# A change to a kernel

A Trainium2 kernel in Tile for eight cores. Each change is traced through the code before it is run; then its result is given, and at the end why.

## The inputs

From the reference program:

~~~python
D_MODEL = 1024
BATCH = 1
SEQ = 2048
DEPTH = 1
HEAD_DIM = 64
A_Q_HEADS = 8
A_KV_HEADS = 2
A_GROUP = A_Q_HEADS // A_KV_HEADS
B_HEADS = 4
B_V_DIM = 2 * HEAD_DIM
A_Q = A_Q_HEADS * HEAD_DIM
A_KV = A_KV_HEADS * HEAD_DIM
B_QK = B_HEADS * 2 * HEAD_DIM
B_V = B_HEADS * B_V_DIM
MIX_WIDTH = A_Q + B_V
IN_WIDTH = A_Q + 2 * A_KV + 2 * B_QK + B_V
D_FF = 4 * D_MODEL
GRID_W = 64
ROPE_THETA = 10000.0
REL_BUCKETS = 32
REL_MAX_DIST = 128
Q_BLOCK = 128
EPS = 1e-6
kernel_name = "hymba_style_gqa_diffattn_encoder_layer"
_drawn_inputs = setup_float32
def setup_float32(seed: int = 0) -> dict:
    key = jax.random.key(0)
    ks = jax.random.split(key, 20)
    f32 = jnp.float32
    nrm = lambda k, shape, s: jax.random.normal(k, shape, f32) * s
    return {
        "x": nrm(ks[0], (BATCH, SEQ, D_MODEL), 1.0),
        "attn_norm_g": 1.0 + nrm(ks[1], (DEPTH, D_MODEL), 0.05),
        "w_in": nrm(ks[2], (DEPTH, D_MODEL, IN_WIDTH), D_MODEL ** -0.5),
        "a_q_norm_g": 1.0 + nrm(ks[3], (DEPTH, HEAD_DIM), 0.05),
        "a_k_norm_g": 1.0 + nrm(ks[4], (DEPTH, HEAD_DIM), 0.05),
        "b_q_norm_g": 1.0 + nrm(ks[5], (DEPTH, HEAD_DIM), 0.05),
        "b_k_norm_g": 1.0 + nrm(ks[6], (DEPTH, HEAD_DIM), 0.05),
        "lambda_q1": nrm(ks[7], (DEPTH, HEAD_DIM), 0.1),
        "lambda_k1": nrm(ks[8], (DEPTH, HEAD_DIM), 0.1),
        "lambda_q2": nrm(ks[9], (DEPTH, HEAD_DIM), 0.1),
        "lambda_k2": nrm(ks[10], (DEPTH, HEAD_DIM), 0.1),
        "b_subln_g": 1.0 + nrm(ks[11], (DEPTH, B_V_DIM), 0.05),
        "rel_bias": nrm(ks[12], (REL_BUCKETS, B_HEADS), 0.5),
        "w_out": nrm(ks[13], (DEPTH, MIX_WIDTH, D_MODEL), MIX_WIDTH ** -0.5),
        "mlp_norm_g": 1.0 + nrm(ks[14], (DEPTH, D_MODEL), 0.05),
        "w_up": nrm(ks[15], (DEPTH, D_MODEL, D_FF), D_MODEL ** -0.5),
        "w_down": nrm(ks[16], (DEPTH, D_FF, D_MODEL), D_FF ** -0.5),
    }
def setup_float32(seed=0):
    import zlib
    import numpy as np
    out = dict(_drawn_inputs(seed))
    spreads = {}
    factors = {'a_q_norm_g': 8.0,
     'a_k_norm_g': 8.0,
     'lambda_k1': 23.44,
     'lambda_q2': 31.866,
     'lambda_k2': 53.156,
     'lambda_q1': 8.0}
    for name, (base, spread) in spreads.items():
        noise = np.random.default_rng([zlib.crc32(name.encode()), seed]).standard_normal(out[name].shape)
        drawn = base * np.exp(spread * noise) if base else spread * noise
        out[name] = __import__('jax').numpy.asarray(drawn.astype(out[name].dtype))
    for name, factor in factors.items():
        out[name] = (out[name] * factor).astype(out[name].dtype)
    return out
def setup_inputs():
    return {k: jnp.asarray(v).astype(jnp.bfloat16) for k, v in setup_float32(0).items()}
~~~

## The kernel

This version passes the check below. Parts that the changes do not touch are left out, as marked.

~~~python
import math
from contextlib import ExitStack
import numpy as np
import ml_dtypes
import concourse.bass as bass
from concourse import mybir
F32 = mybir.dt.float32
BF = mybir.dt.bfloat16
FH = mybir.dt.float16
ACT = mybir.ActivationFunctionType
ALU = mybir.AluOpType
AX = mybir.AxisListType
EPS = 1e-6
LAMBDA_INIT = 0.8 - 0.6 * math.exp(0.0)
GROUPS = [list(range(8))]
def input_shard_spec():
    return {"x": (None, ("core_a", "core_b", "hbm"), None)}
def _rope_tables():
    half = 32
    inv = (1.0 / (np.float32(10000.0) ** (np.arange(0, half, 2, dtype=np.float32) / np.float32(half)))).astype(np.float32)
    pos = np.arange(2048)
    ar = (pos // 64).astype(np.float32)[:, None] * inv[None, :]
    ac = (pos % 64).astype(np.float32)[:, None] * inv[None, :]
    cr, sr, cc, sc = np.cos(ar), np.sin(ar), np.cos(ac), np.sin(ac)
    c = np.concatenate([cr, cr, cc, cc], axis=1)
    s = np.concatenate([-sr, sr, -sc, sc], axis=1)
    return np.concatenate([c, s], axis=1).astype(np.float32)
def _bucket(rel):
    n = np.abs(rel)
    edges = np.array([12, 16, 23, 32, 46, 64, 91])
    large = 8 + (n[..., None] >= edges).sum(-1)
    return (rel > 0) * 16 + np.where(n < 8, n, np.minimum(large, 15))
def _bias_tables():
    t = np.zeros((8, 32, 1032), np.float32)
    for r in range(8):
        left, right = (r + 7) % 8, (r + 1) % 8
        x = np.concatenate([
            1793 + np.arange(512),
            1793 - (left - r) * 256 + np.arange(256),
            2049 - (right - r) * 256 + np.arange(256),
            2048 - 256 * (np.arange(8) - r),
        ])
        b = _bucket(2048 - x)
        t[r, b, np.arange(1032)] = 1.0
        far = b[1024:1032]
        for lo, hi, f in ((0, 512, far[r]), (512, 768, far[left]), (768, 1024, far[right])):
            t[r, f, lo:hi] -= 1.0
    return t.reshape(256, 1032).astype(ml_dtypes.bfloat16)
def _consts():
    c = np.zeros((128, 256), np.float32)
    c[:, 0:128] = np.eye(128)
    c[:, 128:256] = np.eye(128)[::-1]
    return c.astype(ml_dtypes.bfloat16)
def kernel(tc, ins, outs):
    nc = tc.nc
    out = outs[0]
    E_ = mybir.EngineType
    PE = E_.PE
    I32 = mybir.dt.int32
    nc.allow_low_precision(reason="16-bit operands with fp32 accumulation").__enter__()
    nc.allow_non_contiguous_dma(reason="small vectors and column blocks").__enter__()
    rope_d = nc.inline_tensor(_rope_tables(), name="rope_tab")
    oneh_d = nc.inline_tensor(_bias_tables(), name="bias_onehot")
    cons_d = nc.inline_tensor(_consts(), name="const_mats")
    krow = np.zeros((2, 2, 2048), np.float16)
    krow[0, 0], krow[1, 1] = 64.0, 64.0
    krow_d = nc.inline_tensor(krow.reshape(2, 4096), name="k_rows")
    w_d = nc.dram_tensor("bias_line", [4, 1024], FH)
    es = ExitStack()
    P0 = es.enter_context(tc.sbuf_pool(name="P0", bufs=1))
    Ws = ExitStack()
    W = Ws.enter_context(tc.sbuf_pool(name="W", bufs=1, side="right"))
    KVs = ExitStack()
    KV = KVs.enter_context(tc.sbuf_pool(name="KV", bufs=1))
    INs = ExitStack()
    IN = INs.enter_context(tc.sbuf_pool(name="IN", bufs=1, side="right"))
    TM = INs.enter_context(tc.sbuf_pool(name="TM", bufs=1, side="right"))
    PS = es.enter_context(tc.psum_pool(name="PS", bufs=3))
    def b2(name, dt=F32):
        return PS.tile([128, 2, 512] if dt == F32 else [128, 2, 1024], dt, name=name, tag="b2")
    def po(name, dt=F32):
        return PS.tile([128, 2, 512] if dt == F32 else [128, 2, 1024], dt, name=name, tag="o", bufs=1)
    warm = P0.tile([128, 1], F32, name="warm")
    nc.vector.memset(warm[:], 0.0)
    wz = P0.tile([128, 512], BF, name="wz")
    nc.vector.memset(wz[:], 0.0)
    wps = b2("ps_warm")
    def warm_pe(n):
        for _ in range(n):
            nc.tensor.matmul(wps[:, 0, :], lhsT=wz[:, 0:128], rhs=wz[:], start=True, stop=True)
    qaug = KV.tile([128, 8, 256], FH, name="qaug")
    kaug = KV.tile([128, 2, 8, 256], FH, name="kaug")
    nc.vector.memset(kaug[64:128], 0.0)
    nc.vector.memset(qaug[64:128], 0.0)
    x_sb = P0.tile([128, 2, 1024], BF, name="x_sb")
    xv = ins["x"][0].rearrange("(t p) d -> p t d", p=128)
    w_in = ins["w_in"][0].rearrange("(c p) n -> p c n", p=128)
    cons = P0.tile([128, 256], BF, name="cons")
    gT = IN.tile([16, 128], BF, name="gT")
    w_kva = IN.tile([128, 8, 256], BF, name="w_kva")
    w_qa = IN.tile([128, 8, 512], BF, name="w_qa")
    w_kb = IN.tile([128, 8, 512], BF, name="w_kb")
    w_vb = IN.tile([128, 8, 512], BF, name="w_vb")
    w_qb = IN.tile([128, 8, 512], BF, name="w_qb")
    rope = IN.tile([128, 2, 128], F32, name="rope")
    oneh = IN.tile([32, 1032], BF, name="oneh")
    gb = KV.tile([128, 2, 64], BF, name="gb")
    g2 = KV.tile([128, 2], BF, name="g2")
    lamv = KV.tile([128, 4, 64], BF, name="lamv")
    subg = KV.tile([128, 128], BF, name="subg")
    rb = KV.tile([32, 4], BF, name="rb")
    pro = ExitStack()
    pro.enter_context(tc.manual_schedule(engines={E_.SP, E_.Activation, E_.Pool, E_.DVE, E_.PE}))
    warm_pe(14)
    nc.sync.dma_start(out=x_sb[:, 0, :], in_=xv[:, 0, :])
    nc.scalar.dma_start(out=x_sb[:, 1, :], in_=xv[:, 1, :])
    nc.gpsimd.dma_start(out=cons[:], in_=cons_d[:, :])
    nc.scalar.activation(out=warm[:], in_=warm[:], func=ACT.Exp)
    nc.sync.dma_start(out=gT[0:8, :], in_=ins["attn_norm_g"][0].rearrange("(c p) -> c p", p=128))
    nc.sync.dma_start(out=gT[8:16, :], in_=ins["mlp_norm_g"][0].rearrange("(c p) -> c p", p=128))
    nc.sync.dma_start(out=w_kva[:], in_=w_in[:, :, 512:768])
    nc.gpsimd.dma_start(out=gb[:, 1, :], in_=ins["a_k_norm_g"][0].partition_broadcast(128))
    nc.gpsimd.dma_start(out=gb[:, 0, :], in_=ins["a_q_norm_g"][0].partition_broadcast(128))
    nc.gpsimd.dma_start(out=rb[:], in_=ins["rel_bias"][:, :])
    pid_s = nc.sync.partition_id()
    nc.sync.dma_start(
        out=rope[:], in_=rope_d[bass.ds(pid_s * 256, 256), :].rearrange("(t p) c -> p t c", p=128)
    )
    nc.sync.dma_start(out=w_qa[:], in_=w_in[:, :, 0:512])
    nc.sync.dma_start(out=oneh[:], in_=oneh_d[bass.ds(pid_s * 32, 32), :])
    nc.sync.dma_start(out=w_kb[:], in_=w_in[:, :, 1280:1792])
    nc.sync.dma_start(out=w_vb[:], in_=w_in[:, :, 1792:2304])
    nc.sync.dma_start(out=w_qb[:], in_=w_in[:, :, 768:1280])
    ident = cons[:, 0:128]
    antih = P0.tile([128, 128], FH, name="antih")
    identh = P0.tile([128, 128], FH, name="identh")
    nc.vector.tensor_copy(out=identh[:], in_=ident)
    nc.vector.tensor_copy(out=antih[:], in_=cons[:, 128:256])
    onesc = P0.tile([128, 1], BF, name="onesc")
    nc.vector.memset(onesc[:], 1.0)
    recvA = KV.tile([128, 8, 516], FH, name="recvA")
    recvB = [KV.tile([128, 8, 1028], BF, name="recvB%d" % i) for i in range(2)]
    sendA = IN.tile([128, 516], FH, name="sendA")
    sendB = [IN.tile([128, 1028], BF, name="sendB%d" % i) for i in range(2)]
    vA_s = sendA[:, 256:516].bitcast(BF).rearrange("p (t k e) -> p t k e", t=2, k=2)
    vB_s = [t[:, 512:1028].rearrange("p (t h e) -> p t h e", t=2, h=2) for t in sendB]
    nc.vector.memset(vA_s[:, :, :, 64:65], 1.0)
    for t in vB_s:
        nc.vector.memset(t[:, :, :, 128:129], 1.0)
    qpair = KV.tile([128, 4, 256], FH, name="qpair")
    qbT = KV.tile([128, 4, 256], BF, name="qbT")
    mpad = KV.tile([128, 2, 66], BF, name="mpad")
    mhalf = KV.tile([128, 16], F32, name="mhalf")
    nc.gpsimd.memset(mhalf[:], -0.5)
    nc.gpsimd.memset(mpad[:], 0.0)
    def rsqrt_pool(ms, n, pool, tag):
        a = pool.tile([128, n], F32, name="rsp_a", tag=tag + "a")
        nc.gpsimd.tensor_scalar(out=a[:], in0=ms, scalar1=EPS, scalar2=None, op0=ALU.add)
        nc.gpsimd.tensor_tensor(out=a[:], in0=a[:], in1=mhalf[:, 0:n], op=ALU.pow)
        return a
    def rsqrt_dve(ms, n, pool, tag, eps=EPS):
        a = pool.tile([128, n], F32, name="rsq_a", tag=tag + "a")
        nc.vector.tensor_scalar(out=a[:], in0=ms, scalar1=eps, scalar2=None, op0=ALU.add)
        h = pool.tile([128, n], F32, name="rsq_h", tag=tag + "h")
        nc.vector.tensor_scalar(out=h[:], in0=a[:], scalar1=-0.5, scalar2=None, op0=ALU.mult)
        y = pool.tile([128, n], F32, name="rsq_y", tag=tag + "y")
# ... lines 167 to 169 left out
        t = pool.tile([128, n], F32, name="rsq_t", tag=tag + "t")
        for _ in range(2):
# ... lines 172 to 175 left out
    gcol = P0.tile([128, 16], F32, name="gcol")
# ... lines 177 to 179 left out
    xT = IN.tile([128, 8, 256], FH, name="xT")
    ssx = TM.tile([128, 2], F32, name="x_ss")
    rx = []
    for tb in range(2):
        junk = TM.tile([128, 1024], BF, name="x_sq%d" % tb, tag="x_sq")
# ... lines 185 to 189 left out
    for tb in range(2):
        dg = TM.tile([128, 128], FH, name="dg%d" % tb)
        nc.vector.tensor_scalar(out=dg[:], in0=ident, scalar1=rx[tb][:], scalar2=None, op0=ALU.mult)
        dgs.append(dg)
    for tb in range(2):
        ps = b2("ps_x%d" % tb)
# ... lines 196 to 207 left out
        for c in range(4, 8):
            nc.scalar.activation(
                out=xT[:, c, tb * 128:(tb + 1) * 128], in_=ps[:, 1, (c - 4) * 128:(c - 3) * 128], func=ACT.Copy,
                scale=gcol[:, c:c + 1],
            )
    ropeq = IN.tile([128, 2, 2, 64], FH, name="ropeq")
    ropek = IN.tile([128, 2, 2, 64], FH, name="ropek")
    def fold_rope(tab, gi, scl):
        g = gb[:, gi, :]
        gs = IN.tile([128, 2, 64], F32, name="gs%d" % gi)
        nc.vector.tensor_scalar(out=gs[:, 0, :], in0=g, scalar1=scl, scalar2=None, op0=ALU.mult)
        gv = g.rearrange("p (a b c) -> p a b c", a=2, b=2)
        gw = gs[:, 1, :].rearrange("p (a b c) -> p a b c", a=2, b=2)
        nc.vector.tensor_scalar(out=gw[:, :, 0, :], in0=gv[:, :, 1, :], scalar1=scl, scalar2=None, op0=ALU.mult)
        nc.vector.tensor_scalar(out=gw[:, :, 1, :], in0=gv[:, :, 0, :], scalar1=scl, scalar2=None, op0=ALU.mult)
        nc.vector.tensor_tensor(
            out=tab[:], in0=rope[:].rearrange("p t (a d) -> p t a d", a=2),
            in1=gs[:].unsqueeze(1).to_broadcast([128, 2, 2, 64]), op=ALU.mult
        )
    fold_rope(ropek, 1, 1.0)
    def proj(w, n, name, ps=None, part=range(16)):
        if ps is None:
            ps = b2(name)
        for tb in range(2):
            for c in range(8):
                if tb * 8 + c not in part:
                    continue
                nc.tensor.matmul(
                    ps[:, tb, 0:n], lhsT=xT[:, c, tb * 128:(tb + 1) * 128], rhs=w[:, c, 0:n], start=(c == 0), stop=(c == 7)
                )
        return ps
    def hn_sq(src, n, name):
        sq = TM.tile([128, 2, n, 64], F32, name=name + "_sq", tag="sq%d" % n)
        nc.scalar.activation(out=sq[:], in_=src, func=ACT.Square, scale=0.125)
        return sq
    def hn_r(sq, n, name, pool=False):
        ms = TM.tile([128, 2 * n], F32, name=name + "_ms", tag="ms%d" % n)
        nc.vector.tensor_reduce(
            out=ms[:], in_=sq[:].rearrange("p t h d -> p (t h) d"), axis=AX.X, op=ALU.add
        )
        if pool:
            return rsqrt_pool(ms[:], 2 * n, TM, "hp%d" % n)
        return rsqrt_dve(ms[:], 2 * n, TM, "hn%d" % n)
    def hn_xn(src, r, n, name, dt):
        xn = TM.tile([128, 2, n, 64], dt, name=name + "_xn", tag="xn%d%s" % (n, dt))
        rv = r[:].rearrange("p (t h) -> p t h", t=2)
        nc.vector.tensor_tensor(
            out=xn[:], in0=src, in1=rv.unsqueeze(3).to_broadcast([128, 2, n, 64]), op=ALU.mult
        )
        return xn
    def hn_xn_act(src, r, n, name, dt):
        xn = TM.tile([128, 2, n, 64], dt, name=name + "_xn", tag="xn%d%s" % (n, dt))
        for tb in range(2):
            for h in range(n):
                nc.scalar.activation(
                    out=xn[:, tb, h, :], in_=src[:, tb, h, :], func=ACT.Copy, scale=r[:, tb * n + h:tb * n + h + 1]
                )
        return xn
    def do_rope(xn, tab, n, name):
        t1 = TM.tile([128, 2, n, 64], FH, name=name + "_t1", tag="t1%d" % n)
        t2 = TM.tile([128, 2, n, 64], FH, name=name + "_t2", tag="t2%d" % n)
        if n == 8:
            ob = TM.tile([128, 4, 2, 2, 64], FH, name=name + "_ro", tag="ro%d" % n)
        else:
            ob = TM.tile([128, 2, n, 64], FH, name=name + "_ro", tag="ro%d" % n)
# ... lines 273 to 296 left out
    PA = KVs.enter_context(tc.sbuf_pool(name="PA", bufs=2))
    mps = {}
    def a_max(g):
        j, u = g // 8, g % 8
        tb, ch = u // 4, u % 4
        if ch == 0:
            mps[j, tb] = PA.tile([128, 2, 4], F32, name="mp", tag="mp")
        mp = mps[j, tb]
        ps = b2("ps_mx")
        for kk in range(2):
            nc.tensor.matmul(
                ps[:, kk, :],
                lhsT=qpair[kk * 64:(kk + 1) * 64, j, tb * 128:(tb + 1) * 128],
                rhs=recvA[kk * 64:(kk + 1) * 64, ch * 2:ch * 2 + 2, 0:256],
                start=True,
                stop=True,
            )
        nc.vector.tensor_reduce(out=mp[:, :, ch], in_=ps[:], axis=AX.X, op=ALU.max)
        if ch == 3:
            nc.vector.tensor_reduce(out=mpad[:, tb, 64:66], in_=mp[:], axis=AX.X, op=ALU.max)
    def a_aug(j, tb):
        ps = b2("ps_mt")
        nc.tensor.matmul(ps[0:66, 0, 0:128], lhsT=mpad[:, tb, :], rhs=ident, start=True, stop=True)
        nc.vector.tensor_scalar(
            out=qaug[64:66, :, tb * 128:(tb + 1) * 128].rearrange("p (k j) q -> p k j q", k=2)[:, :, j, :],
            in0=ps[64:66, 0, 0:128].unsqueeze(1).to_broadcast([2, 2, 128]),
            scalar1=-1.0 / 64, scalar2=None, op0=ALU.mult,
        )
    def hv(ps, n):
        return ps[:, :, 0:n * 64].rearrange("p t (h d) -> p t h d", h=n)
    def transpose8(tp, bank, src, idt):
        for tb in range(2):
            xf = src[:, tb].rearrange("p n d -> p (n d)")
            for h in range(4):
                nc.tensor.transpose(
                    tp[:, bank, h * 256 + tb * 128:h * 256 + (tb + 1) * 128], xf[:, h * 128:(h + 1) * 128], idt
                )
    def bias_lines():
        wl = IN.tile([4, 1024], FH, name="wl")
        ps = b2("p_w")
        for i in range(2):
            nc.tensor.matmul(ps[0:4, i, :], lhsT=rb[:], rhs=oneh[:, i * 512:(i + 1) * 512], start=True, stop=True)
        nc.scalar.copy(out=wl[:], in_=ps[0:4].rearrange("p a b -> p (a b)"))
        nc.sync.dma_start(out=w_d[:, :], in_=wl[:])
        rbb = IN.tile([32, 4, 128], BF, name="rbb")
        nc.gpsimd.tensor_copy(out=rbb[:], in_=rb[:].unsqueeze(2).to_broadcast([32, 4, 128]))
        return rbb
    def hankel(start, n):
        v = w_d[:, bass.ds(start, n)]
        return bass.AP(v.tensor, v.offset, [[1, 128], [1024, 4], [1, n]])
    hk = IN.tile([128, 4, 640], FH, name="hk")
    cfar = KV.tile([128, 4, 8], F32, name="cfar")
    ebias = KV.tile([128, 4, 768], BF, name="ebias")
    def near_bias(h):
        ps = b2("p_e%d" % h)
        nc.tensor.matmul(ps[:, 0, 0:256], lhsT=antih[:], rhs=hk[:, h, 128:384], start=True, stop=True)
        nc.tensor.matmul(ps[:, 0, 256:512], lhsT=antih[:], rhs=hk[:, h, 0:256], start=True, stop=True)
        nc.tensor.matmul(ps[:, 1, 0:256], lhsT=antih[:], rhs=hk[:, h, 384:640], start=True, stop=True)
        nc.scalar.activation(out=ebias[:, h, :], in_=ps[:].rearrange("p a b -> p (a b)")[:, 0:768], func=ACT.Exp)
    def hn_rows(ps, n, name):
        pc = TM.tile([128, 2, n, 64], F32, name=name + "_pc", tag="pc%d" % n)
        nc.scalar.copy(out=pc[:], in_=hv(ps, n))
        ms = TM.tile([128, 2 * n], F32, name=name + "_ms", tag="ms%d" % n)
        junk = TM.tile([128, 2, n, 64], BF, name=name + "_jk", tag="jk%d" % n)
        rs = []
        for tb in range(2):
            for h in range(n):
                nc.scalar.activation(
                    out=junk[:, tb, h, :], in_=pc[:, tb, h, :], func=ACT.Square, scale=0.125,
                    accum_out=ms[:, tb * n + h:tb * n + h + 1],
                )
            rs.append(rsqrt_pool(ms[:, tb * n:(tb + 1) * n], n, TM, "hp%d%d" % (n, tb)))
        return pc, rs
    def hn_apply(pc, rs, n, name, eng):
        xn = TM.tile([128, 2, n, 64], BF, name=name + "_xn", tag="xnr%d" % n)
        for tb in range(2):
            eng.tensor_tensor(
                out=xn[:, tb], in0=pc[:, tb], in1=rs[tb][:].unsqueeze(2).to_broadcast([128, n, 64]), op=ALU.mult
            )
        return xn
    with tc.collective(replica_groups=GROUPS, shared_outs=[recvA[:], recvB[0][:], recvB[1][:]], sems=3) as cc:
        semA, *semB = cc.sems
        pka = proj(w_kva, 256, "p_kva")
        sq = hn_sq(hv(pka, 2), 2, "ka")
        r = hn_r(sq, 2, "ka", True)
        nc.scalar.copy(out=vA_s[:, :, :, 0:64], in_=pka[:, :, 128:256].rearrange("p t (k e) -> p t k e", k=2))
        fold_rope(ropeq, 0, 0.125)
        pqa = proj(w_qa, 512, "p_qa")
        xn = hn_xn(hv(pka, 2), r, 2, "ka", FH)
        kr = do_rope(xn, ropek, 2, "ka")
        tp = po("tp_ka", FH)
        for tb in range(2):
            nc.tensor.transpose(tp[:, 0, tb * 128:(tb + 1) * 128], kr[:, tb].rearrange("p n d -> p (n d)"), identh[:])
        nc.vector.tensor_copy(out=sendA[:, 0:256], in_=tp[:, 0, 0:256])
        cc.remote_dma_broadcast_einops(recvA[:], sendA[:], remote_sem=semA, repeat="R p f -> S p R f")
        cc.wait_inc(semA, 16, acquire=[recvA[:]])
        rbb = bias_lines()
        nc.sync.dma_start(out=kaug[64:66].rearrange("p k s t -> p (k s t)"), in_=krow_d[:, :])
        for i, k in enumerate(["b_q_norm_g", "b_k_norm_g"]):
            for c in range(2):
# ... lines 397 to 410 left out
        tp = po("tp_qp", FH)
        for j in range(4):
            for tb in range(2):
# ... lines 414 to 416 left out
                )
        nc.scalar.copy(out=qpair[:, 0, :], in_=tp[:, 0, 0:256])
        nc.scalar.copy(out=qpair[:, 1:4, :].rearrange("p j t -> p (j t)"), in_=tp[:, 0, 256:1024])
        nc.sync.dma_start(out=kaug[0:64, 1], in_=recvA[64:128, :, 0:256])
        nc.sync.dma_start(out=qaug[0:64, 4:8, :], in_=qpair[64:128, :, :])
        for i in range(2):
            nc.scalar.copy(
                out=vB_s[i][:, :, :, 0:128],
                in_=pvb[:, :, i * 256:(i + 1) * 256].rearrange("p t (h e) -> p t h e", h=2),
            )
        a_max(0)
        pqb = proj(w_qb, 512, "p_qb", None, range(0, 6))
        xk = hn_apply(pck, rk, 8, "kb", nc.vector)
        a_max(1)
        tp = po("tp_kb", BF)
        transpose8(tp, 0, xk, ident)
        for i in range(2):
            nc.scalar.copy(out=sendB[i][:, 0:512], in_=tp[:, 0, i * 512:(i + 1) * 512])
            cc.remote_dma_broadcast_einops(recvB[i][:], sendB[i][:], remote_sem=semB[i], repeat="R p f -> S p R f")
        for i in range(2):
            cc.wait_inc(semB[i], 16, acquire=[recvB[i][:]])
        gate_t = P0.tile([1, 1], BF, name="gate")
        nc.gpsimd.tensor_copy(out=gate_t[:], in_=sendB[1][0:1, 0:1])
    nc.gpsimd.tensor_copy(out=qaug[0:64, 0:4, :], in_=qpair[0:64, :, :])
    nc.gpsimd.tensor_copy(out=kaug[0:64, 0], in_=recvA[0:64, :, 0:256])
    w_out_sb = W.tile([128, 8, 1024], BF, name="w_out_sb")
    nc.gpsimd.tensor_copy(out=w_out_sb[0:1, 0, 0:1], in_=gate_t[:])
    nc.sync.dma_start(out=w_out_sb[:], in_=ins["w_out"][0].rearrange("(c p) n -> p c n", p=128))
    gqk = KV.tile([128, 1], F32, name="gqk")
    nc.gpsimd.tensor_tensor(out=gqk[:], in0=g2[:, 0:1], in1=g2[:, 1:2], op=ALU.mult)
    nc.gpsimd.tensor_scalar(out=gqk[:], in0=gqk[:], scalar1=0.125, scalar2=None, op0=ALU.mult)
    proj(w_qb, 512, "p_qb", pqb, range(6, 11))
    a_max(2)
    proj(w_qb, 512, "p_qb", pqb, range(11, 16))
    a_max(3)
    ps = po("p_cf")
    for h in range(4):
        nc.tensor.matmul(ps[:, 0, h * 8:h * 8 + 8], lhsT=rbb[:, h, :], rhs=oneh[:, 1024:1032], start=True, stop=True)
    nc.scalar.copy(out=cfar[:].rearrange("p h r -> p (h r)"), in_=ps[:, 0, 0:32])
    a_max(4)
    a_aug(0, 0)
    pcq, rq = hn_rows(pqb, 8, "qb")
    a_max(5)
    xq = hn_apply(pcq, rq, 8, "qb", nc.gpsimd)
    lp = KV.tile([128, 2, 64], F32, name="lp")
    nc.gpsimd.tensor_tensor(out=lp[:], in0=lamv[:, 0:2, :], in1=lamv[:, 2:4, :], op=ALU.mult)
    ls = KV.tile([128, 2], F32, name="ls")
    nc.vector.tensor_reduce(out=ls[:], in_=lp[:], axis=AX.X, op=ALU.add)
    le = KV.tile([128, 2], F32, name="le")
    nc.scalar.activation(out=le[:], in_=ls[:], func=ACT.Exp)
    neglam = KV.tile([128, 1], F32, name="neglam")
    nc.gpsimd.tensor_tensor(out=neglam[:], in0=le[:, 1:2], in1=le[:, 0:1], op=ALU.subtract)
    nc.gpsimd.tensor_scalar(out=neglam[:], in0=neglam[:], scalar1=-LAMBDA_INIT, scalar2=None, op0=ALU.add)
    pro.close()
    def qb_transpose():
        tp = b2("tp_qb", BF)
        transpose8(tp, 0, xq, ident)
        nc.scalar.activation(
            out=qbT[:].rearrange("p h t -> p (h t)"), in_=tp[:, 0, :], func=ACT.Copy, scale=gqk[:]
        )
    w_up_sb = {}
    w_up = ins["w_up"][0].rearrange("(c p) n -> p c n", p=128)
    def load_up(pool, i, gate=True):
        t = pool.tile([128, 8, 1024], BF, name="w_up_sb%d" % i)
        if gate:
            nc.gpsimd.tensor_copy(out=t[0:1, 0, 0:1], in_=gate_t[:])
        nc.sync.dma_start(out=t[:], in_=w_up[:, :, i * 1024:(i + 1) * 1024])
        w_up_sb[i] = t
    Us = ExitStack()
    ATs = ExitStack()
    pools = {}
    def open_pools():
        INs.close()
        U = Us.enter_context(tc.sbuf_pool(name="U", bufs=1, side="right", reuse_waits="tile"))
        load_up(U, 0)
        load_up(U, 1)
        pools["PB"] = ATs.enter_context(tc.sbuf_pool(name="PB", bufs=2, side="right", reuse_waits="tile"))
    mixed = P0.tile([128, 2, 1024], BF, name="mixed")
    mixA = mixed[:, :, 0:512].rearrange("p t (k j e) -> p t k j e", k=2, j=4)
    slots = {}
    for e in (nc.vector, nc.gpsimd):
        p_ = e.partition_id()
        slots[e] = (e, e.snap(p_), e.snap((p_ + 7) % 8), e.snap((p_ + 1) % 8))
    ptB = {}
    def b_scores(h, s):
        if s == 0:
            ptB[h] = pools["PB"].tile([128, 8, 2, 2, 256], BF, name="ptB", tag="ptB")
        pt = ptB[h]
        st = b2("stB")
        for kt in range(2):
# ... lines 507 to 520 left out
    def b_fix(h, eng, sm, sl_, sr):
        pt = ptB[h]
        def fix(sl, kt0, kt1, q0, q1, e0, e1):
            a = pt[:, bass.ds(sl, 1), :, kt0:kt1, q0:q1].rearrange("p s c k q -> p (s c) (k q)")
            e = ebias[:, h, e0:e1].unsqueeze(1).to_broadcast([128, 2, e1 - e0])
            eng.tensor_tensor(out=a, in0=a, in1=e, op=ALU.mult)
        fix(sm, 0, 2, 0, 256, 0, 512)
        fix(sl_, 1, 2, 0, 128, 512, 640)
        fix(sr, 0, 1, 128, 256, 640, 768)
    started = set()
    uid = [0]
    def acc(o, bank, ap, lhsT, rhs, last):
        key = (uid[0], bank)
        nc.tensor.matmul(
            ap, lhsT=lhsT, rhs=rhs, start=key not in started, stop=last, skip_group_check=True
        )
        started.add(key)
    def b_pv(h, s, o):
        pt = ptB[h]
        for kt in range(2):
            vofs = 512 + kt * 258 + (h % 2) * 129
            for i in range(4):
                bank, ofs = (0, i * 129) if i < 3 else (1, 0)
                acc(
                    o, bank, o[:, bank, ofs:ofs + 129], pt[:, s, i // 2, kt, (i % 2) * 128:(i % 2 + 1) * 128],
                    recvB[h // 2][:, s, vofs:vofs + 129], s == 7 and kt == 1,
                )
    osBs = {}
    def b_evac(h, o):
        os_ = PA.tile([128, 4, 129], F32, name="osB", tag="osB", bufs=2)
        nc.vector.tensor_copy(out=os_[:, 0:3, :], in_=o[:, 0, 0:387].rearrange("p (i e) -> p i e", i=3))
        nc.vector.tensor_copy(out=os_[:, 3, :], in_=o[:, 1, 0:129])
        osBs[h] = os_
    def b_post(h):
        os_ = osBs[h]
        r = PA.tile([128, 4], F32, name="rB", tag="rB")
        nc.vector.reciprocal(out=r[:], in_=os_[:, :, 128])
        yield
        nc.vector.tensor_scalar(out=r[:, 2:4], in0=r[:, 2:4], scalar1=neglam[:], scalar2=None, op0=ALU.mult)
        yield
        ob = PA.tile([128, 2, 128], F32, name="obB", tag="obB", bufs=1)
        for qb in range(2):
            t = PA.tile([128, 128], F32, name="tB", tag="tB")
            nc.vector.tensor_scalar(out=t[:], in0=os_[:, qb, 0:128], scalar1=r[:, qb:qb + 1], scalar2=None, op0=ALU.mult)
            yield
            nc.vector.scalar_tensor_tensor(
                out=ob[:, qb, :], in0=os_[:, 2 + qb, 0:128], scalar=r[:, 2 + qb:3 + qb], in1=t[:], op0=ALU.mult, op1=ALU.add
            )
            yield
        yc = PA.tile([128, 2, 128], F32, name="ycB", tag="ycB", bufs=1)
        nc.vector.tensor_scalar(out=yc[:], in0=ob[:], scalar1=-(2.0 ** 72), scalar2=2.0 ** 72, op0=ALU.max, op1=ALU.min)
        yield
        sq = PA.tile([128, 2, 128], F32, name="sqB", tag="sqB", bufs=1)
        nc.vector.scalar_tensor_tensor(out=sq[:], in0=yc[:], scalar=2.0 ** -64, in1=yc[:], op0=ALU.mult, op1=ALU.mult)
        yield
        ss = PA.tile([128, 2], F32, name="ssB", tag="ssB")
        nc.vector.tensor_reduce(out=ss[:], in_=sq[:], axis=AX.X, op=ALU.add)
        yield
        fin = PA.tile([128, 2], F32, name="finB", tag="finB")
        nc.vector.tensor_scalar(
            out=fin[:], in0=ss[:], scalar1=2.0 ** 64, scalar2=1.0 - LAMBDA_INIT, op0=ALU.is_lt, op1=ALU.mult
        )
        yield
        ms = PA.tile([128, 2], F32, name="msB", tag="msB")
        nc.vector.tensor_scalar(out=ms[:], in0=ss[:], scalar1=2.0 ** 64, scalar2=2.0 ** 57, op0=ALU.min, op1=ALU.mult)
        yield
        nc.vector.tensor_scalar(out=ms[:], in0=ms[:], scalar1=EPS, scalar2=None, op0=ALU.add)
        yield
        rr = PA.tile([128, 2], F32, name="rrB", tag="rrB")
        nc.gpsimd.tensor_tensor(out=rr[:], in0=ms[:], in1=mhalf[:, 0:2], op=ALU.pow)
        yield
        nc.vector.tensor_tensor(out=rr[:], in0=rr[:], in1=fin[:], op=ALU.mult)
        yield
        for qb in range(2):
            nc.vector.scalar_tensor_tensor(
                out=mixed[:, qb, 512 + h * 128:512 + (h + 1) * 128], in0=ob[:, qb, :], scalar=rr[:, qb:qb + 1],
                in1=subg[:], op0=ALU.mult, op1=ALU.mult,
            )
            yield
    ptA = {}
    def a_scores(j, u):
        tb, kv, half = u // 4, (u // 2) % 2, u % 2
        h = kv * 4 + j
        st = b2("stA")
        for i in range(8):
            nc.tensor.matmul(
                st[:, i // 4, (i % 4) * 128:(i % 4 + 1) * 128],
                lhsT=kaug[:, kv, half * 4 + i // 2, (i % 2) * 128:(i % 2 + 1) * 128],
                rhs=qaug[:, h, tb * 128:(tb + 1) * 128],
                start=True,
                stop=True,
            )
        pt = PA.tile([128, 8, 128], BF, name="ptA", tag="ptA", bufs=3)
# ... lines 614 to 617 left out
    def a_pv(j, u, o):
        tb, kv, half = u // 4, (u // 2) % 2, u % 2
        pt = ptA[j, u]
        ofs = 129 + (kv * 2 + tb) * 65
        for i in range(8):
            vofs = 256 + (i % 2) * 130 + kv * 65
            acc(
                o, 1, o[:, 1, ofs:ofs + 65], pt[:, i, :],
                recvA[:, half * 4 + i // 2, vofs:vofs + 65].bitcast(BF), half == 1 and i == 7,
            )
    def a_evac(j, o):
        ov = o[:, 1, 129:389].rearrange("p (k t e) -> p t k e", k=2, t=2)
        r = PA.tile([128, 2, 2], F32, name="rA", tag="rA")
        nc.vector.reciprocal(out=r[:], in_=ov[:, :, :, 64])
        nc.vector.tensor_tensor(
            out=mixA[:, :, :, j, :], in0=ov[:, :, :, 0:64], in1=r[:].unsqueeze(3).to_broadcast([128, 2, 2, 64]), op=ALU.mult
        )
    mixT = P0.tile([128, 8, 256], BF, name="mixT")
    xps = {}
    def xacc(d, cs):
        if d // 4 not in xps:
            xps[d // 4] = b2("x1T%d" % (d // 4))
        t = xps[d // 4]
        uid[0] = 100 + d // 4
        ap = t[:, (d % 4) // 2, (d % 2) * 256:(d % 2 + 1) * 256]
        for c in cs:
            if c < 0:
                for tb in range(2):
                    acc(t, (d % 4) // 2, ap[:, tb * 128:(tb + 1) * 128], x_sb[:, tb, d * 128:(d + 1) * 128], ident, False)
            else:
                acc(t, (d % 4) // 2, ap, w_out_sb[:, c, d * 128:(d + 1) * 128], mixT[:, c, :], c == 7)
    def mix_t(c0, n):
        tp = b2("tp_mix", BF)
        for c in range(c0, c0 + n):
            for tb in range(2):
                nc.tensor.transpose(
                    tp[:, 0, (c - c0) * 256 + tb * 128:(c - c0) * 256 + (tb + 1) * 128],
                    mixed[:, tb, c * 128:(c + 1) * 128], ident,
                )
        nc.scalar.copy(out=mixT[:, c0:c0 + n, :].rearrange("p c t -> p (c t)"), in_=tp[:, 0, 0:n * 256])
    with tc.manual_schedule(engines={PE}):
        o = None
        post = None
        for st_ in range(5):
            for u in range(8):
# ... lines 663 to 713 left out
        for _ in b_post(2):
            pass
        for d in range(4, 8):
            xacc(d, range(-1, 2))
        o = po("acc")
        uid[0] = 50
        for s_ in range(8):
            b_pv(3, s_, o)
        b_evac(3, o)
        for _ in b_post(3):
            pass
        for d in range(4, 8):
            xacc(d, range(2, 4))
        mix_t(4, 3)
        for d in range(8):
            xacc(d, range(4, 7))
        mix_t(7, 1)
        for d in range(8):
            xacc(d, (7,))
    ATs.close()
    KVs.close()
    ML = es.enter_context(tc.sbuf_pool(name="ML", bufs=1, reuse_waits="tile"))
    MT = es.enter_context(tc.sbuf_pool(name="MT", bufs=2, reuse_waits="tile"))
    hT = ML.tile([128, 8, 256], BF, name="hT")
    sqT = ML.tile([128, 8, 256], BF, name="sqT")
    x1b = ML.tile([128, 8, 256], BF, name="x1b")
    x1 = ML.tile([128, 2, 1024], F32, name="x1")
    for d in range(8):
        ap = xps[d // 4][:, (d % 4) // 2, (d % 2) * 256:(d % 2 + 1) * 256]
        if d % 2:
            nc.scalar.activation(out=hT[:, d, :], in_=ap, func=ACT.Copy, scale=gcol[:, 8 + d:9 + d])
        else:
            nc.vector.tensor_scalar(out=hT[:, d, :], in0=ap, scalar1=gcol[:, 8 + d:9 + d], scalar2=None, op0=ALU.mult)
    for i in range(2):
        v = xps[i][:].rearrange("p a b -> p (a b)")
# ... lines 749 to 755 left out
    for i in range(4):
        t = ML.tile([128, 8, 1024], BF, name="w_dn%d" % i)
# ... lines 758 to 761 left out
    uT = ML.tile([128, 32, 256], BF, name="uT")
    def up(f4):
        ps = b2("ps_u")
# ... lines 765 to 774 left out
        ur = MT.tile([128, 1024], BF, name="ur", tag="ur")
# ... lines 776 to 779 left out
    r2 = P0.tile([128, 2], F32, name="r2")
# ... lines 781 to 783 left out
        ps = po("ps_ss")
# ... lines 785 to 800 left out
    ysb = ML.tile([128, 2, 1024], BF, name="ysb")
    Us.close()
    YP = es.enter_context(tc.sbuf_pool(name="YP", bufs=1, side="right", reuse_waits="tile"))
    pieces = [(0, 0, 512), (0, 512, 512), (1, 0, 512), (1, 512, 256), (1, 768, 256)]
    yall = [YP.tile([128, 8, n], BF, name="yall%d" % i) for i, (_, _, n) in enumerate(pieces)]
    with tc.collective(replica_groups=GROUPS, shared_outs=[y[:] for y in yall], sems=len(pieces)) as cc:
        for i, (tb, d0, n) in enumerate(pieces):
# ... lines 808 to 819 left out
            )
            cc.wait_inc(cc.sems[i], 16, acquire=[yall[i][:]])
            nc.sync.dma_start(
                out=out[0].rearrange("(r t p) d -> p t r d", r=8, t=2)[:, tb, :, d0:d0 + n], in_=yall[i][:]
# ... lines 824 to 827 left out
~~~

## The check

Each version is built for the chip and then run in the instruction-level simulator with its race detector on. The run must end, and the outputs must be finite and agree with the reference within bounds. A version can fail by a data race, a semaphore race, a deadlock, NaN or inf, wrong values, a read of memory that it has not written, or a refusal by the build. The simulator fills memory that was never written with NaN and refuses most reads of bytes that still belong to an earlier tile. Tile gives a tile its slot at its first write; tiles of one tag take their slots in the order in which the code first writes them, while other ready work may be reordered; a deadlock over slots is found when the kernel is built.

## Change 1, to the kernel above

~~~diff
--- before.py
+++ after.py
@@ -46,6 +46,11 @@
         for lo, hi, f in ((0, 512, far[r]), (512, 768, far[left]), (768, 1024, far[right])):
             t[r, f, lo:hi] -= 1.0
     return t.reshape(256, 1032).astype(ml_dtypes.bfloat16)
+def _far_tables():
+    t = np.zeros((8, 32, 2304), np.float32)
+    for r in range(8):
+        t[r, _bucket(np.arange(2304) - 256 * r - 255), np.arange(2304)] = 1.0
+    return t.reshape(256, 2304).astype(ml_dtypes.bfloat16)
 def _consts():
     c = np.zeros((128, 256), np.float32)
     c[:, 0:128] = np.eye(128)
@@ -62,6 +67,8 @@
     rope_d = nc.inline_tensor(_rope_tables(), name="rope_tab")
     oneh_d = nc.inline_tensor(_bias_tables(), name="bias_onehot")
     cons_d = nc.inline_tensor(_consts(), name="const_mats")
+    onef_d = nc.inline_tensor(_far_tables(), name="bias_onehot_all")
+    wf_d = nc.dram_tensor("bias_line_all", [4, 2304], BF)
     krow = np.zeros((2, 2, 2048), np.float16)
     krow[0, 0], krow[1, 1] = 64.0, 64.0
     krow_d = nc.inline_tensor(krow.reshape(2, 4096), name="k_rows")
@@ -109,6 +116,7 @@
     lamv = KV.tile([128, 4, 64], BF, name="lamv")
     subg = KV.tile([128, 128], BF, name="subg")
     rb = KV.tile([32, 4], BF, name="rb")
+    rbs = KV.tile([32, 4], BF, name="rbs")
     pro = ExitStack()
     pro.enter_context(tc.manual_schedule(engines={E_.SP, E_.Activation, E_.Pool, E_.DVE, E_.PE}))
     warm_pe(14)
@@ -122,6 +130,10 @@
     nc.gpsimd.dma_start(out=gb[:, 1, :], in_=ins["a_k_norm_g"][0].partition_broadcast(128))
     nc.gpsimd.dma_start(out=gb[:, 0, :], in_=ins["a_q_norm_g"][0].partition_broadcast(128))
     nc.gpsimd.dma_start(out=rb[:], in_=ins["rel_bias"][:, :])
+    frow = IN.tile([128, 256], BF, name="frow")
+    nc.gpsimd.dma_start(out=frow[:, 0:64], in_=ins["b_q_norm_g"][0].partition_broadcast(128))
+    nc.gpsimd.dma_start(out=frow[:, 64:128], in_=ins["b_k_norm_g"][0].partition_broadcast(128))
+    nc.gpsimd.dma_start(out=frow[:, 128:256], in_=ins["rel_bias"].rearrange("b h -> (b h)").partition_broadcast(128))
     pid_s = nc.sync.partition_id()
     nc.sync.dma_start(
         out=rope[:], in_=rope_d[bass.ds(pid_s * 256, 256), :].rearrange("(t p) c -> p t c", p=128)
@@ -139,7 +151,8 @@
     onesc = P0.tile([128, 1], BF, name="onesc")
     nc.vector.memset(onesc[:], 1.0)
     recvA = KV.tile([128, 8, 516], FH, name="recvA")
-    recvB = [KV.tile([128, 8, 1028], BF, name="recvB%d" % i) for i in range(2)]
+    recvBt = KV.tile([128, 2, 8, 1028], BF, name="recvBt")
+    recvB = [recvBt[:, i] for i in range(2)]
     sendA = IN.tile([128, 516], FH, name="sendA")
     sendB = [IN.tile([128, 1028], BF, name="sendB%d" % i) for i in range(2)]
     vA_s = sendA[:, 256:516].bitcast(BF).rearrange("p (t k e) -> p t k e", t=2, k=2)
@@ -225,6 +238,22 @@
             in1=gs[:].unsqueeze(1).to_broadcast([128, 2, 2, 64]), op=ALU.mult
         )
     fold_rope(ropek, 1, 1.0)
+    fb = IN.tile([128, 192], F32, name="fb")
+    nc.vector.scalar_tensor_tensor(
+        out=fb[:, 0:64], in0=frow[:, 0:64], scalar=8.0, in1=frow[:, 64:128], op0=ALU.mult, op1=ALU.mult
+    )
+    nc.vector.tensor_scalar(out=fb[:, 64:192], in0=frow[:, 128:256], scalar1=2.0, scalar2=None, op0=ALU.mult)
+    nc.vector.scalar_tensor_tensor(out=fb[:], in0=fb[:], scalar=-1.0, in1=fb[:], op0=ALU.mult, op1=ALU.max)
+    fm = IN.tile([128, 2], F32, name="fm")
+    nc.vector.tensor_reduce(out=fm[:, 0:1], in_=fb[:, 0:64], axis=AX.X, op=ALU.max)
+    nc.vector.tensor_reduce(out=fm[:, 1:2], in_=fb[:, 64:192], axis=AX.X, op=ALU.max)
+    fi = P0.tile([1, 2], I32, name="fi")
+    ff = KV.tile([128, 1], F32, name="ff")
+    nc.vector.tensor_scalar(
+        out=ff[:], in0=fm[:, 0:1], scalar1=fm[:, 1:2], scalar2=60.0, op0=ALU.add, op1=ALU.is_lt
+    )
+    nc.vector.tensor_copy(out=fi[:, 0:1], in_=ff[0:1, :])
+    nc.vector.tensor_scalar(out=rbs[:], in0=rb[:], scalar1=ff[0:32, :], scalar2=None, op0=ALU.mult)
     def proj(w, n, name, ps=None, part=range(16)):
         if ps is None:
             ps = b2(name)
@@ -335,11 +364,11 @@
         wl = IN.tile([4, 1024], FH, name="wl")
         ps = b2("p_w")
         for i in range(2):
-            nc.tensor.matmul(ps[0:4, i, :], lhsT=rb[:], rhs=oneh[:, i * 512:(i + 1) * 512], start=True, stop=True)
+            nc.tensor.matmul(ps[0:4, i, :], lhsT=rbs[:], rhs=oneh[:, i * 512:(i + 1) * 512], start=True, stop=True)
         nc.scalar.copy(out=wl[:], in_=ps[0:4].rearrange("p a b -> p (a b)"))
         nc.sync.dma_start(out=w_d[:, :], in_=wl[:])
         rbb = IN.tile([32, 4, 128], BF, name="rbb")
-        nc.gpsimd.tensor_copy(out=rbb[:], in_=rb[:].unsqueeze(2).to_broadcast([32, 4, 128]))
+        nc.gpsimd.tensor_copy(out=rbb[:], in_=rbs[:].unsqueeze(2).to_broadcast([32, 4, 128]))
         return rbb
     def hankel(start, n):
         v = w_d[:, bass.ds(start, n)]
@@ -374,7 +403,7 @@
                 out=xn[:, tb], in0=pc[:, tb], in1=rs[tb][:].unsqueeze(2).to_broadcast([128, n, 64]), op=ALU.mult
             )
         return xn
-    with tc.collective(replica_groups=GROUPS, shared_outs=[recvA[:], recvB[0][:], recvB[1][:]], sems=3) as cc:
+    with tc.collective(replica_groups=GROUPS, shared_outs=[recvA[:], recvBt[:]], sems=3) as cc:
         semA, *semB = cc.sems
         pka = proj(w_kva, 256, "p_kva")
         sq = hn_sq(hv(pka, 2), 2, "ka")
@@ -432,9 +461,9 @@
         transpose8(tp, 0, xk, ident)
         for i in range(2):
             nc.scalar.copy(out=sendB[i][:, 0:512], in_=tp[:, 0, i * 512:(i + 1) * 512])
-            cc.remote_dma_broadcast_einops(recvB[i][:], sendB[i][:], remote_sem=semB[i], repeat="R p f -> S p R f")
+            cc.remote_dma_broadcast_einops(recvB[i], sendB[i][:], remote_sem=semB[i], repeat="R p f -> S p R f")
         for i in range(2):
-            cc.wait_inc(semB[i], 16, acquire=[recvB[i][:]])
+            cc.wait_inc(semB[i], 16, acquire=[recvB[i]])
         gate_t = P0.tile([1, 1], BF, name="gate")
         nc.gpsimd.tensor_copy(out=gate_t[:], in_=sendB[1][0:1, 0:1])
     nc.gpsimd.tensor_copy(out=qaug[0:64, 0:4, :], in_=qpair[0:64, :, :])
@@ -444,7 +473,13 @@
     nc.sync.dma_start(out=w_out_sb[:], in_=ins["w_out"][0].rearrange("(c p) n -> p c n", p=128))
     gqk = KV.tile([128, 1], F32, name="gqk")
     nc.gpsimd.tensor_tensor(out=gqk[:], in0=g2[:, 0:1], in1=g2[:, 1:2], op=ALU.mult)
+    gqz = KV.tile([128, 1], F32, name="gqz")
     nc.gpsimd.tensor_scalar(out=gqk[:], in0=gqk[:], scalar1=0.125, scalar2=None, op0=ALU.mult)
+    nc.gpsimd.tensor_scalar(out=gqz[:], in0=gqk[:], scalar1=-1.0 / 64, scalar2=None, op0=ALU.add)
+    nc.gpsimd.tensor_tensor(out=gqz[:], in0=gqz[:], in1=ff[:], op=ALU.mult)
+    nc.gpsimd.tensor_scalar(out=gqz[:], in0=gqz[:], scalar1=1.0 / 64, scalar2=None, op0=ALU.add)
+    subz = KV.tile([128, 128], BF, name="subz")
+    nc.gpsimd.tensor_scalar(out=subz[:], in0=subg[:], scalar1=ff[:], scalar2=None, op0=ALU.mult)
     proj(w_qb, 512, "p_qb", pqb, range(6, 11))
     a_max(2)
     proj(w_qb, 512, "p_qb", pqb, range(11, 16))
@@ -472,7 +507,7 @@
         tp = b2("tp_qb", BF)
         transpose8(tp, 0, xq, ident)
         nc.scalar.activation(
-            out=qbT[:].rearrange("p h t -> p (h t)"), in_=tp[:, 0, :], func=ACT.Copy, scale=gqk[:]
+            out=qbT[:].rearrange("p h t -> p (h t)"), in_=tp[:, 0, :], func=ACT.Copy, scale=gqz[:]
         )
     w_up_sb = {}
     w_up = ins["w_up"][0].rearrange("(c p) n -> p c n", p=128)
@@ -551,8 +586,10 @@
         nc.vector.tensor_copy(out=os_[:, 0:3, :], in_=o[:, 0, 0:387].rearrange("p (i e) -> p i e", i=3))
         nc.vector.tensor_copy(out=os_[:, 3, :], in_=o[:, 1, 0:129])
         osBs[h] = os_
-    def b_post(h):
+    def b_post(h, dst=None, gain=None):
         os_ = osBs[h]
+        if dst is None:
+            dst, gain = mixed[:, :, 512 + h * 128:512 + (h + 1) * 128], subz
         r = PA.tile([128, 4], F32, name="rB", tag="rB")
         nc.vector.reciprocal(out=r[:], in_=os_[:, :, 128])
         yield
@@ -593,8 +630,8 @@
         yield
         for qb in range(2):
             nc.vector.scalar_tensor_tensor(
-                out=mixed[:, qb, 512 + h * 128:512 + (h + 1) * 128], in0=ob[:, qb, :], scalar=rr[:, qb:qb + 1],
-                in1=subg[:], op0=ALU.mult, op1=ALU.mult,
+                out=dst[:, qb, :], in0=ob[:, qb, :], scalar=rr[:, qb:qb + 1],
+                in1=gain[:], op0=ALU.mult, op1=ALU.mult,
             )
             yield
     ptA = {}
@@ -646,8 +683,8 @@
                     acc(t, (d % 4) // 2, ap[:, tb * 128:(tb + 1) * 128], x_sb[:, tb, d * 128:(d + 1) * 128], ident, False)
             else:
                 acc(t, (d % 4) // 2, ap, w_out_sb[:, c, d * 128:(d + 1) * 128], mixT[:, c, :], c == 7)
-    def mix_t(c0, n):
-        tp = b2("tp_mix", BF)
+    def mix_t(c0, n, tp=None):
+        tp = b2("tp_mix", BF) if tp is None else tp
         for c in range(c0, c0 + n):
             for tb in range(2):
                 nc.tensor.transpose(
@@ -730,6 +767,82 @@
         mix_t(7, 1)
         for d in range(8):
             xacc(d, (7,))
+    safe = nc.values_load(
+        fi[:, 0:1], min_val=0, max_val=1, skip_runtime_bounds_check_because="a comparison's result is 0 or 1"
+    )
+    with tc.If(safe == 0, preferred_fallthrough_block=False), tc.sbuf_pool(name="SL", bufs=1, side="right") as SL:
+        onef = SL.tile([32, 2304], BF, name="onef")
+        nc.sync.dma_start(out=onef[:], in_=onef_d[bass.ds(pid_s * 32, 32), :])
+        wlf = SL.tile([4, 2304], BF, name="wlf")
+        ps = b2("ps_sl")
+        tp = po("tp_sl", BF)
+        for i in range(5):
+            n = min(512, 2304 - i * 512)
+            nc.tensor.matmul(ps[0:4, 0, 0:n], lhsT=rb[:], rhs=onef[:, i * 512:i * 512 + n], start=True, stop=True)
+            nc.vector.tensor_copy(out=wlf[:, i * 512:i * 512 + n], in_=ps[0:4, 0, 0:n])
+        nc.sync.dma_start(out=wf_d[:, :], in_=wlf[:])
+        cm = SL.tile([128, 2], F32, name="cm")
+        nc.vector.memset(cm[:], 0.0)
+        for c in range(2):
+            nc.vector.tensor_scalar(
+                out=cm[c * 64:(c + 1) * 64, c:c + 1], in0=gqk[c * 64:(c + 1) * 64, :], scalar1=64.0, scalar2=None,
+                op0=ALU.mult,
+            )
+        hf4 = SL.tile([128, 4, 2176], BF, name="hf4")
+        nc.sync.dma_start(out=hf4[:], in_=bass.AP(wf_d[:, :].tensor, 0, [[1, 128], [2304, 4], [1, 2176]]))
+        s1 = pools["PB"].tile([128, 8192], BF, name="s1", tag="ptB")
+        s2 = pools["PB"].tile([128, 8192], BF, name="s2", tag="ptB")
+        sf, pf = s1[:, 0:4096].bitcast(F32), s1[:, 4096:6144]
+        pt = s1[:, 6144:8192].rearrange("p (k q) -> p k q", k=16)
+        kf = s2[:, 0:2048].rearrange("p (s k) -> p s k", s=8)
+        vf = s2[:, 2048:2048 + 2064].rearrange("p (s t e) -> p s t e", s=8, t=2)
+        hf = s2[:, 4112:4112 + 2048]
+        osf = SL.tile([128, 4, 129], F32, name="osf")
+        osBs[4] = osf
+        yf = SL.tile([128, 2, 128], BF, name="yf")
+        qz = SL.tile([128, 128], BF, name="qz")
+        mx = SL.tile([128, 3], F32, name="mx")
+        with tc.For_i(0, 2) as g, tc.For_i(0, 2) as hh:
+            nc.vector.tensor_copy(out=kf, in_=recvBt[:, bass.ds(g, 1), :, bass.ds(hh * 256, 256)])
+            for kt in range(2):
+                nc.vector.tensor_copy(
+                    out=vf[:, :, kt, :], in_=recvBt[:, bass.ds(g, 1), :, bass.ds(hh * 129 + (512 + kt * 258), 129)]
+                )
+            with tc.For_i(0, 2) as c, tc.For_i(0, 2) as qb:
+                nc.vector.tensor_copy(out=hf, in_=hf4[:, bass.ds(g * 2 + hh, 1), bass.ds(128 - qb * 128, 2048)])
+                nc.vector.tensor_scalar(
+                    out=qz[:], in0=qbT[:, bass.ds(g * 2 + hh, 1), bass.ds(qb * 128, 128)], scalar1=cm[:, bass.ds(c, 1)],
+                    scalar2=None, op0=ALU.mult,
+                )
+                for b in range(2):
+                    for a in range(2):
+                        k0 = b * 2 + a
+                        nc.tensor.matmul(
+                            ps[:, a, :], lhsT=qz[:], rhs=kf[:, 2 * k0:2 * k0 + 2, :], start=True, stop=False
+                        )
+                        nc.tensor.matmul(
+                            ps[:, a, :], lhsT=cons[:, 128:256], rhs=hf[:, k0 * 512:(k0 + 1) * 512], start=False, stop=True
+                        )
+                    nc.scalar.copy(out=sf[:, b * 1024:(b + 1) * 1024], in_=ps[:].rearrange("p a k -> p (a k)"))
+                nc.vector.tensor_reduce(out=mx[:, 0:1], in_=sf, axis=AX.X, op=ALU.max)
+                nc.vector.tensor_scalar(out=mx[:, 1:2], in0=mx[:, 0:1], scalar1=-1.0, scalar2=None, op0=ALU.mult)
+                nc.scalar.activation(out=pf, in_=sf, func=ACT.Exp, bias=mx[:, 1:2])
+                for kt in range(16):
+                    nc.tensor.transpose(
+                        tp[:, kt // 8, (kt % 8) * 128:(kt % 8 + 1) * 128], pf[:, kt * 128:(kt + 1) * 128], ident
+                    )
+                nc.vector.tensor_copy(out=pt.rearrange("p k q -> p (k q)"), in_=tp[:].rearrange("p a b -> p (a b)"))
+                for kt in range(16):
+                    nc.tensor.matmul(
+                        ps[:, 0, 0:129], lhsT=pt[:, kt, :], rhs=vf[:, kt // 2, kt % 2, :], start=(kt == 0), stop=(kt == 15)
+                    )
+                nc.vector.tensor_copy(out=osf[:, bass.ds(c * 2 + qb, 1), :], in_=ps[:, 0, 0:129])
+            for _ in b_post(4, yf, subg):
+                pass
+            nc.vector.tensor_copy(out=mixed[:, :, bass.ds(512 + g * 256 + hh * 128, 128)], in_=yf[:])
+        mix_t(4, 4, tp)
+        for d in range(8):
+            xacc(d, range(4, 8))
     ATs.close()
     KVs.close()
     ML = es.enter_context(tc.sbuf_pool(name="ML", bufs=1, reuse_waits="tile"))
~~~

### Trace

1. Hunks in order.
- `_far_tables`, `onef_d`, `wf_d`: new DRAM constants [256, 2304] and a DRAM scratch [4, 2304].
- `rbs`: KV tile, 8 bytes per partition.
- `frow`: IN tile, three Pool DMAs.
- `recvBt` [128, 2, 8, 1028] replaces two tiles, with `recvB[i]` as views.
- `fb`, `fm`, `ff`, `fi`: DVE arithmetic that forms a flag.
- `bias_lines` reads `rbs`. `shared_outs` has two entries, and the remote DMA and acquire name views.
- `gqz`, `subz`: Pool arithmetic. `qbT` is scaled by `gqz`.
- `b_post` gains `dst` and `gain`; `mix_t` gains `tp`.
- A new `tc.If(safe == 0)` holds pool SL, one b2 tile, one "o" tile, two ptB tiles, nested loops and extra `xacc` calls.

2. Which way does the branch go? `fb[:, 0:64]` is 8·gq·gk, with both gains 1 ± 0.05 and neither named in `factors`. A large product is about 1.3, so `fm[:, 0:1]` is near 10. `fb[:, 64:192]` is 2·rel_bias with sigma 0.5 over 128 draws, so its maximum is about 3. `scalar_tensor_tensor` with -1.0 and `max` takes the absolute value in place, element on element. The sum of about 13 is below 60, so `ff` is 1.0 on all 128 partitions, `fi` is 1, and `safe == 0` is false on every core. The block must build but is not executed.

3. Is everything in the flag written before it is read? `frow[:, 0:64]`, `[64:128]` and `[128:256]` are each filled by a DMA; rel_bias (32×4) flattens to 128 values. Both columns of `fm` are reduced before `ff`. `fi[:, 1:2]` stays unwritten, but `values_load` reads `fi[:, 0:1]` only. `ff[0:1, :]` into `fi` is fp32 to int32 on partition 0. The Pool DMAs wait on no DVE result, so DVE waiting for `frow` closes no cycle.

4. Are the values unchanged on this path? `rbs` is rb × 1.0, exact in bf16, and it precedes `bias_lines` in the code. `gqz` is (gqk − 1/64)·1 + 1/64. With gqk near 0.125 the fp32 rounding is around 1e-8. Could the new op catch gqk before its 0.125 factor? The `gqk` scaling line precedes the first `gqz` line, and Tile tracks that dependency. `subz` is subg × 1.0, exact. `subg` and `g2` are filled in left-out lines, and `g2` was already read at this place.

5. Are these operands legal? The Pool operations touch SBUF only. The [128, 1] scalar `ff` is fp32, and the Trainium skill allows a pointer scalar beside an immediate on the Vector engine, as in the `ff` line. All start at partition 0, so no two SBUF inputs of one DVE instruction start in different quadrants. In the block, `cm[c*64:...]` and `gqk[c*64:...]` start together.

6. Does merging `recvB` break the exchange? `recvBt[:, i]` is 8·1028 contiguous elements per partition, the same shape as before. Send i carries `semB[i]`, and its acquire names the same view. While half 0 is read after `semB[0]`, remote writes may land in half 1, which is disjoint. `b_pv` indexes `recvB[h // 2][:, s, vofs:vofs + 129]`, valid on a view. `sems=3` still feeds `semA` and two more. Whether `shared_outs` must list each destination exactly is builder behaviour the page does not print; `recvBt[:]` covers both views.

7. PSUM for the block: b2 has three slots of two banks and "o" one, in all eight. `xps[0]` and `xps[1]` hold two b2 slots. `ps_sl` needs the third, last used by `tp_mix`, whose last reader is the copy in `mix_t(7, 1)`. `tp_sl` needs "o", whose last tile was evacuated by `b_evac(3, o)`. `mix_t(4, 4, tp)` and `b_post` ask for no new PSUM. The slots come free without anything inside the block, so no cycle appears.

8. ptB slots: `s1` and `s2` are 8192·2 = 16384 bytes, equal to 8·2·2·256·2. Two slots exist, and the ptB tiles of heads 2 and 3 are finished after `b_pv(3, s_, o)`. Inside `s1`: 0–4096, 4096–6144, 6144–8192. Inside `s2`: 2048 + 2064 + 2048 = 6160, below 8192.

9. Space, rounding tiles to 32 bytes. P0 is about 14560. KV: large tiles plus the new `rbs`, `ff`, `gqz`, `subz` come to 66240. PA is 14848. The left side is then 95648. Right: W 16384, U 32768, PB 32768. SL: 4608 + 4608 + 32 + 17408 + 2080 + 512 + 256 + 32 = 29536. The total is 207104 against about 208 KiB, leaving about 5,700 bytes. Left-out tiles could eat into this, but none is printed. The IN growth is 512 + 768 + 32, small.

10. Loop indices in the block. First trip g = hh = 0: K columns 0–255, V columns 512 and 770, each 129 wide. Last trip, g = hh = 1: K 256–511; V 641 and 899, ending at 1028, the row's end. `hf4` starts at 128 for qb = 0 and 0 for qb = 1, and 128 + 2048 = 2176 fits. The `wf_d` pattern ends at 127 + 2175 = 2302 within each row of 2304. Five pieces of `onef` are 4·512 + 256, each within one bank.

11. Would the builder reject shapes? `kf` is [128, 8, 256] and its source [128, 1, 8, 256]; `osf[:, ds, :]` is [128, 1, 129] against [128, 129]. Element counts match, and the unit dim adds no step. The Trainium skill does not say how the builder treats a unit dim, so this remains open rather than a fault. PE operands pair bf16 with bf16, the transpose output `tp` is bf16, and ScalarE and VectorE alone read PSUM.

12. Accumulation on the untaken path: `xacc(d, range(4, 8))` uses keys already in `started`, so start is false and the main groups keep their flags. The readers of `xps` after the block see the finished sums. In the taken case `subz` is zero, so the first sum lacks B and the block adds it, which is consistent.

13. Does `b_post` still write correctly? `dst` is `mixed[:, :, 512 + h * 128:...]`, indexed `dst[:, qb, :]`, the same bytes as before, with gain `subz[:]`.

14. Weighing: no executed line gives a race, an unwritten read or a changed value. The riskiest new access is the merged `recvBt` under remote writes, closed by `cc.wait_inc(semB[i], 16, acquire=[recvB[i]])` on the same view. The residual risk is in the build: unit dims in dynamic slices, nested loops inside the If, and about 5,700 bytes of space. The forecast is a pass, with a build refusal as the most likely alternative.

Verdict before the run: it passes the check (chance of passing: 72 in 100).

### Result

The version passed the check.

## Why change 1 passed

A near version deadlocked:

~~~text
concourse.bass_interp.DeadlockException: Deadlock detected!
Tile ps_sf_2191 (needed by I-2138, BassTileLoopBlock from kernel.py::804) is waiting for a slot of tag 'b2' of pool 'PS' (bufs=3); only 2 of that tag's slots are held (by x1T0_1799, x1T1_1932), but this control-flow block can't start until as many are free as its body uses.
If the tiles on a line above must be live at the same time, raise bufs= for their tag or give some of them another tag.
Core 0, ins I-2270, InstMatmult from kernel.py::690 deadlocked waiting for instruction I-2268, InstTensorCopy from kernel.py::844 to complete in instruction I-2270
[cut]
~~~

From that version to this one (the hunks that bear on the fault; one other is left out):

~~~diff
--- before.py
+++ after.py
@@ -775,7 +775,8 @@
         nc.sync.dma_start(out=onef[:], in_=onef_d[bass.ds(pid_s * 32, 32), :])
         wlf = SL.tile([4, 2304], BF, name="wlf")
+        ps = b2("ps_sl")
+        tp = po("tp_sl", BF)
         for i in range(5):
             n = min(512, 2304 - i * 512)
-            ps = b2("p_wf")
             nc.tensor.matmul(ps[0:4, 0, 0:n], lhsT=rb[:], rhs=onef[:, i * 512:i * 512 + n], start=True, stop=True)
             nc.vector.tensor_copy(out=wlf[:, i * 512:i * 512 + n], in_=ps[0:4, 0, 0:n])
@@ -815,5 +816,4 @@
                 )
                 for b in range(2):
-                    ps = b2("ps_sf")
                     for a in range(2):
                         k0 = b * 2 + a
@@ -828,5 +828,4 @@
                 nc.vector.tensor_scalar(out=mx[:, 1:2], in0=mx[:, 0:1], scalar1=-1.0, scalar2=None, op0=ALU.mult)
                 nc.scalar.activation(out=pf, in_=sf, func=ACT.Exp, bias=mx[:, 1:2])
-                tp = b2("tp_pf", BF)
                 for kt in range(16):
                     nc.tensor.transpose(
@@ -834,14 +833,13 @@
                     )
                 nc.vector.tensor_copy(out=pt.rearrange("p k q -> p (k q)"), in_=tp[:].rearrange("p a b -> p (a b)"))
-                o = po("acc")
                 for kt in range(16):
                     nc.tensor.matmul(
-                        o[:, 0, 0:129], lhsT=pt[:, kt, :], rhs=vf[:, kt // 2, kt % 2, :], start=(kt == 0), stop=(kt == 15)
+                        ps[:, 0, 0:129], lhsT=pt[:, kt, :], rhs=vf[:, kt // 2, kt % 2, :], start=(kt == 0), stop=(kt == 15)
                     )
-                nc.vector.tensor_copy(out=osf[:, bass.ds(c * 2 + qb, 1), :], in_=o[:, 0, 0:129])
+                nc.vector.tensor_copy(out=osf[:, bass.ds(c * 2 + qb, 1), :], in_=ps[:, 0, 0:129])
             for _ in b_post(4, yf, subg):
                 pass
             nc.vector.tensor_copy(out=mixed[:, :, bass.ds(512 + g * 256 + hh * 128, 128)], in_=yf[:])
-        mix_t(4, 4)
+        mix_t(4, 4, tp)
         for d in range(8):
             xacc(d, range(4, 8))
~~~

The easiest place to break was PSUM. The pool has three `b2` slots and one `o` slot. `xps[0]` and `xps[1]` (x1T0, x1T1) hold two `b2` slots across the `tc.If`, because they are read after it and also receive `xacc(d, range(4, 8))` inside it. One `b2` slot is left.

The near version made `b2("ps_sf")` in both trips of `for b in range(2)` and `b2("tp_pf", BF)`, all inside the `For_i` nest: three `b2` tiles in the body. The rule comes from the message: a control-flow block "can't start until as many are free as its body uses". The named transpose in `mix_t` likely waits on the copy into `mixed`, which is the last line of that loop's body and cannot run while the loop has not started.

This version makes `ps = b2("ps_sl")` once. Its first write is the `wlf` matmul, before the nest, so the body reuses a held slot and asks for no further `b2` slot. `tp = po("tp_sl", BF)` takes the single `o` slot, free after `b_evac(3, o)`; the P·V product goes to `ps`, so no `acc` tile is needed, and `mix_t(4, 4, tp)` reuses `tp`.

The flag is 1 for the test inputs, so the block is built; its arithmetic is not run.

On a chip. No chip run of this version is shown, and a pass in the simulator leaves that open.

The trace in hindsight. The forecast was right. Step 7 decided it: it counts two held `b2` slots, one left for `ps_sl`, one `o` slot for `tp_sl`, and no further PSUM request. It does not name the loop-start rule shown by the message. The recounted totals agree: P0 14560, KV 66240, PA 14848, SL 29536, 207104 in all, about 5,700 bytes left before unprinted tiles. The result settles step 11's doubt about unit dims in dynamic slices and step 6's about `shared_outs`: both build. Steps 10 and 12's taken branch stay not run. Step 9 rests partly on left-out lines.

To carry over. When a control-flow block is added while accumulators that its body does not use stay live across it, count per tag the tiles its body first writes, Python-unrolled trips included, against the slots still free; a tile first written before the loop and reused inside adds nothing to that demand.
